# A change to a kernel

A Trainium2 kernel in Tile for eight cores. Each change is traced through the code before it is run; then its result is given, and at the end why.

## The inputs

From the reference program:

~~~python
D_MODEL = 2048
BATCH = 1
SEQ = 256
DEPTH = 1
CHUNK = 64
MIX_WIDTH = D_MODEL
CONV_CH = MIX_WIDTH // 2
SSM_CH = MIX_WIDTH - CONV_CH
CONV_WIDTH = 31
SSM_GROUP_WIDTH = 16
SSM_GROUPS = SSM_CH // SSM_GROUP_WIDTH
SSM_STATE = 64
IN_COLS = 2 * CONV_CH + 2 * SSM_CH
N_GROUPS = 4
EXPERTS_PER_GROUP = 8
TOP_K = 2
D_EXPERT = 512
EPS = 1e-6
kernel_name = 'hymba_conformer_s5_hmoe_trunk'
~~~

## The kernel

This version passes the check below. Parts that the changes do not touch are left out, as marked.

~~~python
import numpy as np
import ml_dtypes
import concourse.bass as bass
import concourse.tile as tile
from concourse import mybir
BF = mybir.dt.bfloat16
F32 = mybir.dt.float32
ALU = mybir.AluOpType
AF = mybir.ActivationFunctionType
AX = mybir.AxisListType
RG = [list(range(8))]
ALL8 = ("core_a", "core_b", "hbm")
EPS = 1e-6
MAGIC = 12582912.0
HOOK = None
def input_shard_spec():
    return {
        "conv_w": (None, None, ALL8),
        "conv_b": (None, ALL8),
        "conv_ln_g": (None, ALL8),
        "conv_ln_b": (None, ALL8),
        "ssm_a_re": (None, ALL8, None),
# ... lines 23 to 35 left out
def _const_table():
    q = np.arange(128)
    ident = np.eye(128)
    upper = (q[:, None] < q[None, :]).astype(np.float32)
    ones = np.ones((128, 128))
    same_i = (q[:, None] % 16 == q[None, :] % 16).astype(np.float32)
    gmask = ((q[:, None] // 64) == ((q[None, :] % 32) // 16)).astype(np.float32)
    iota = np.tile(np.arange(256)[None, :], (128, 1))
    e2 = np.zeros((128, 128))
    e2[64:80] = (q[:16, None] // 2) == (q[None, :] // 16)
    e8 = np.zeros((128, 128))
    e8[64:72] = q[:8, None] == (q[None, :] // 16)
    return np.concatenate(
        [ident, upper, ones, same_i, gmask, e2, e8, iota], axis=1
    ).astype(ml_dtypes.bfloat16)
def kernel(tc, ins, outs):
    nc = tc.nc
    V, S, T, G, SP = nc.vector, nc.scalar, nc.tensor, nc.gpsimd, nc.sync
    pid = nc.partition_id()
    out = outs[0]
    def dump(name, ap):
        if HOOK is not None:
            HOOK(nc, name, ap)
    stream = []
    def wload(o, i, depth=3):
        d = SP.dma_start(out=o, in_=i)
        if len(stream) >= depth:
            tc.add_manual_dep(
                d.ins,
                stream[-depth].ins.name,
                mybir.DependencyInfo(mybir.DependencyClass.Sync, mybir.DependencyReason.DATA),
                reason="stream window",
            )
        stream.append(d)
        return d
    with (
        tc.tile_pool(name="big", bufs=1) as big,
        tc.tile_pool(name="mo", bufs=1) as mo,
        tc.tile_pool(name="mid", bufs=1) as mid,
        tc.tile_pool(name="ps", bufs=1, space=bass.MemoryType.PSUM) as pp,
    ):
        K1 = 1024
        where = {}
        def put(pool, base, items):
            off = base
            for nm, kb in items:
                where[nm] = (pool, int(off))
                off += int(kb * 1024)
            return off
        put(big, 96.25 * K1, [("tab", 8), ("magT", 4), ("pa", 4), ("pb", 4), ("pc", 4), ("pd", 4), ("st1", 2), ("BT", 1), ("bb", 0.75)])
        where["bm1"] = (big, int(122 * K1))
        put(big, 80 * K1, [("g2row", 1)])
        put(big, 72 * K1, [("rre", 4), ("rim", 4)])
        for a, b in (("rnd", "pa"), ("junk", "pb"), ("diag", "pc"), ("q1", "pa"), ("q2", "pb"), ("q3", "pc"), ("q4", "pd"), ("bm0", "pd")):
            where[a] = where[b]
        put(mo, 0, [("wo", 8), ("Y", 16), ("XG", 8), ("LG", 2.5), ("dg", 8)])
        where["ypart"] = where["wo"]
        where["xg"] = where["dg"]
        put(mo, 8 * K1, [("sgm0", 2), ("sgm1", 2), ("hm0", 1), ("hm1", 1), ("hmT", 2), ("yE0", 2), ("yE1", 2), ("Sel", 1), ("SelW", 1), ("SWT", 1)])
        end = put(mo, 42.5 * K1, [("zp", 1.25), ("zz", 2), ("u", 1), ("gt", 1), ("sgt", 1), ("valB", 1), ("th", 1), ("yv", 1), ("gt2", 1), ("ys4", 1), ("yc2", 1), ("yhs", 1), ("yhc", 1), ("vr", 2)])
        end = max(end, put(mo, 42.5 * K1, [("xoT", 1), ("t1", 2), ("t2", 2), ("x1T", 2), ("x1gT", 2), ("sqx", 2), ("x1t", 2)]))
        end = max(end, put(mo, 42.5 * K1, [("ysl", 8), ("O", 8)]))
        end = put(mo, end, [("x1F", 2)])
        put(mo, 34.5 * K1, [("rB0", 1), ("rB1", 1), ("rb0", 1), ("rb1", 1), ("x1gb", 1), ("x1gt", 1)])
        where["stq1"] = where["th"]
        where["stq0"] = where["valB"]
        where["x2"] = where["sgm0"]
        where["sq2"] = where["sgm1"]
        where["of"] = where["hm0"]
        def at(shape, dt, name):
            pool, off = where[name]
            return pool.tile(shape, dt, name=name, offset=off)
        def bank(i, shape, dt=F32, name=None):
            return pp.tile(shape, dt, tag=f"bank{i}", name=name or f"bank{i}")
        sched = tc.manual_schedule(engines={mybir.EngineType.PE, mybir.EngineType.DVE, mybir.EngineType.Activation, mybir.EngineType.Pool, mybir.EngineType.SP})
        sched.__enter__()
        ct = mid.tile([46, 128], BF, name="ct")
        SP.dma_start(out=ct[0:16, :], in_=ins["c"][0].rearrange("(k p) -> k p", p=128))
        cst_d = nc.inline_tensor(_const_table(), name="cst_table")
        cst = mid.tile([128, 7 * 128 + 256], BF, name="cst")
        SP.dma_start(out=cst[:], in_=cst_d[:, :])
        ident, upper, ones, same_i, gmask, e2, e8 = [cst[:, 128 * i : 128 * (i + 1)] for i in range(7)]
        iota = cst[:, 896:1152]
        b6 = ins["b_ada"][0].rearrange("(m d) -> m d", m=6)
        ada6 = ins["w_ada"][0].rearrange("(k p) (m d) -> p k m d", p=128, m=6)
        def load_ada(m, kb):
            t = big.tile([128, 16, 256], BF, name=f"wada{m}", offset=int(kb * K1))
            for hh in range(2):
                wload(t[:, 8 * hh : 8 * hh + 8, :], ada6[:, 8 * hh : 8 * hh + 8, m, bass.ds(pid * 256, 256)])
            return t
        rta = mid.tile([8, 128], BF, name="rta")
        rt = mid.tile([37, 128], BF, name="rt")
        ldr = mid.tile([1, 8], BF, name="ldr")
        bts = mid.tile([128, 2, 4, 16], BF, name="bts")
        cts = mid.tile([128, 2, 2, 64], BF, name="cts")
        fr = mid.tile([72, 2, 256], BF, name="fr")
        RWb = mid.tile([128, 2, 36], BF, name="RWb")
        brow = mid.tile([1, 36], BF, name="brow")
        xo = mid.tile([128, 2, 256], BF, name="xo")
        xt = big.tile([128, 2, 2048], BF, name="xt", offset=64 * K1)
# ... lines 136 to 151 left out
        small += [
            (xo[:], xs[:, :, bass.ds(pid * 256, 256)]),
            (fr[64:72, 0, :], ins["final_norm_g"][:].rearrange("(r c) -> r c", r=8)),
            (fr[64:72, 1, :], b6[5].rearrange("(r c) -> r c", r=8)),
            (RWb[:, :, 0:4], ins["router_group_w"][0, bass.ds(pid * 256, 256), :].rearrange("(b p) g -> p b g", p=128)),
        ]
        for g in range(4):
            small.append((RWb[:, :, 4 + 8 * g : 12 + 8 * g], ins["router_expert_w"][0, g, bass.ds(pid * 256, 256), :].rearrange("(b p) e -> p b e", p=128)))
        small += [
            (brow[:, 0:4], ins["router_group_b"][:, :]),
            (brow[:, 4:36], ins["router_expert_b"][:, :, :].rearrange("o g e -> o (g e)")),
        ]
        def some_small(n):
            for o, i in small[:n]:
                SP.dma_start(out=o, in_=i)
            del small[:n]
        for b in range(2):
            wload(xt[:, b, :], xs[:, b, :])
        wada = [load_ada(0, 16)]
# ... lines 171 to 173 left out
        win = big.tile([128, 16, 3, 128], BF, name="win", offset=0)
        win3 = big.tile([128, 16, 128], BF, name="win3", offset=64 * K1)
# ... lines 176 to 182 left out
        wo = at([128, 16, 256], BF, "wo")
# ... lines 184 to 187 left out
        nhalf = mid.tile([128, 1], F32, name="nhalf")
        G.memset(nhalf[:], -0.5)
        def rsq(o, i):
            G.tensor_tensor(o, i, nhalf[:].to_broadcast([128, i.shape[-1]]), ALU.pow)
        identf = mid.tile([128, 128], F32, name="identf")
        V.tensor_copy(identf[:], ident)
        onesf = mid.tile([128, 128], F32, name="onesf")
        V.memset(onesf[:], 1.0)
        samef = mid.tile([128, 128], F32, name="samef")
        V.tensor_copy(samef[:], same_i)
        e2f = mid.tile([80, 128], F32, name="e2f")
        V.tensor_copy(e2f[64:80, :], e2[64:80, :])
        ev1 = mid.tile([128, 8, 4], F32, name="ev1")
        EV = mid.tile([128, 512], F32, name="EV")
        ev2 = EV[0:8, :]
        evq = EV[32:40, :].rearrange("r (i t) -> r i t", i=2)
        evg2 = EV[64:80, 0:256]
        evk = EV[96:104, 0:36]
        evsh = mid.tile([128, 8, 2], F32, name="evsh")
        Y = at([128, 2, 8, 512], BF, "Y")
        XG = at([128, 8, 512], BF, "XG")
        LG = at([128, 8, 74], F32, "LG")
        x1F = at([128, 2, 256], F32, "x1F")
        cctx = tc.collective(
            replica_groups=RG,
            shared_outs=[ev1[:], ev2, evsh[:], evg2, evk, evq, Y[:], XG[:], LG[:], x1F[:]],
            sems=8,
        )
        cc = cctx.__enter__()
        def bcast(sem, pairs, acquire, **kw):
            inc = 0
            for o, i, pat in pairs:
                inc += cc.remote_dma_broadcast_einops(o, i, remote_sem=cc.sems[sem], repeat=pat, **kw)
            cc.wait_inc(cc.sems[sem], inc, acquire=acquire)
        psc = bank(7, [128, 16], BF, "psc")
        T.transpose(psc[:], ct[0:16, :], ident[0:16, 0:16])
        cT = mid.tile([128, 46], F32, name="cT")
        V.tensor_copy(cT[:, 0:16], psc[:])
        th16 = mid.tile([128, 16], F32, name="th16")
# ... lines 227 to 229 left out
        chl = mid.tile([128, 16, 2], BF, name="chl")
        V.tensor_copy(chl[:, :, 0], th16[:])
        V.tensor_sub(chl[:, :, 1], th16[:], chl[:, :, 0])
        def colmods(ps, m):
            for b in range(2):
                for k in range(16):
                    T.matmul(ps[:, b, :], wada[m][:, k, 128 * b : 128 * b + 128], chl[:, k, :], start=k == 0, stop=k == 15)
        mods = mid.tile([128, 5, 2], F32, name="mods")
        psq = bank(7, [128, 8], BF, "psq")
        T.transpose(psq[:], rta[:], ident[0:8, 0:8])
        pra = mid.tile([128, 8], F32, name="pra")
        V.tensor_copy(pra[:], psq[:])
        psl = bank(7, [128, 8], F32, "psl")
        T.matmul(psl[:], ones[0:1, :], ldr[:], start=True, stop=True)
        sm = mid.tile([128, 24, 4], F32, name="sm")
        ldt, dtv, lr, li, mag, f0, cs, sn, nr, ni, den, fre, fim, t0, t1, t2 = [sm[:, i, :] for i in range(16)]
# ... lines 246 to 263 left out
        bcol = cT[:, 16:28].rearrange("p (b m) -> p m b", b=2)
        n2g = cT[:, 44:46]
        magT = at([128, 4, 256], F32, "magT")
# ... lines 267 to 269 left out
        ssx = mid.tile([128, 2], F32, name="ssx")
# ... lines 271 to 273 left out
        tab = at([128, 2, 4, 256], F32, "tab")
# ... lines 275 to 281 left out
        xT = big.tile([128, 16, 256], BF, name="xT", offset=72 * K1)
# ... lines 283 to 289 left out
        S.activation(cosT, sinT, AF.Sin, scale=3.1415925)
        S.activation(sinT, sinT, AF.Sin, scale=6.283185)
        S.activation(cosT, cosT, AF.Square)
        warm = mid.tile([128, 1], F32, name="warm")
# ... lines 294 to 317 left out
        bb = at([128, 3, 4, 16], F32, "bb")
        def fb(ap):
            return ap.unsqueeze(2).to_broadcast([128, 4, 16])
        G.tensor_tensor(bb[:, 0], bts[:, 0], fb(fre), ALU.mult)
# ... lines 322 to 328 left out
        rb = mid.tile([128, 256], F32, name="rb")
        V.tensor_copy(rb[:], psr[:])
        V.tensor_copy(cts[:, :, 1, :], cts[:, :, 0, :])
        CT = mid.tile([128, 3, 128], F32, name="CT")
# ... lines 333 to 342 left out
        pr_ = mid.tile([128, 37], F32, name="pr_")
        V.tensor_copy(pr_[:], psrt[:])
        dg = at([128, 31, 128], BF, "dg")
        prh = mid.tile([128, 31], F32, name="prh")
        V.tensor_scalar(prh[:], pr_[:, 0:31], 0.5, None, ALU.mult)
        zp = at([128, 2, 286], BF, "zp")
        V.memset(zp[:, :, 0:30], 0.0)
        gsc = mid.tile([128, 2], F32, name="gsc")
        V.tensor_scalar(gsc[:, 0:1], pr_[:, 34:35], 0.5, None, ALU.mult)
        V.tensor_scalar(gsc[:, 1:2], pr_[:, 35:36], 0.25, None, ALU.mult)
        gs = mid.tile([128, 16], F32, name="gs")
# ... lines 354 to 356 left out
        hT = big.tile([128, 16, 2, 258], BF, name="hT", offset=80 * K1)
# ... lines 358 to 360 left out
        psp = [bank(i, [128, 257], F32, f"psp{i}") for i in range(4)]
        def pmm(f, k):
            for a in range(2):
                T.matmul(psp[f][:], (win3[:, k, :] if f == 3 else win[:, k, f, :]), hT[:, k, a, 0:257], start=k == 0 and a == 0, stop=k == 15 and a == 1)
# ... lines 365 to 369 left out
        bp = mid.tile([128, 4], F32, name="bp")
        gm4 = gmask.rearrange("p (b g h) -> p b g h", b=4, g=2)
        bm2 = [at([128, 4, 2, 16], F32, f"bm{i}") for i in range(2)]
        BT = at([128, 2, 128], F32, "BT")
# ... lines 374 to 380 left out
        for k in range(16, 31):
            S.activation(dg[:, k, :], ident, AF.Copy, scale=prh[:, k : k + 1])
        def pbias(f, scale=None):
            if scale is None:
                V.tensor_copy(bp[:, f : f + 1], psp[f][:, 256:257])
            else:
                V.tensor_scalar(bp[:, f : f + 1], psp[f][:, 256:257], scale, None, ALU.mult)
            return bp[:, f : f + 1]
# ... lines 389 to 401 left out
        pa = at([128, 1024], F32, "pa")
        pb = at([128, 1024], F32, "pb")
        pc_ = at([128, 1024], F32, "pc")
        pd = at([128, 1024], F32, "pd")
        def prod(b):
            cl = slice(256 * b, 256 * b + 256)
            br, bi = bu[b][:, 0, :], bu[b][:, 1, :]
            V.tensor_tensor(pa[:, cl], cosT[:, cl], br, ALU.mult)
            V.tensor_tensor(pb[:, cl], sinT[:, cl], bi, ALU.mult)
            G.tensor_tensor(pa[:, cl], pa[:, cl], pb[:, cl], ALU.add)
            V.tensor_tensor(pc_[:, cl], cosT[:, cl], bi, ALU.mult)
            V.tensor_tensor(pd[:, cl], sinT[:, cl], br, ALU.mult)
            G.tensor_tensor(pc_[:, cl], pc_[:, cl], pd[:, cl], ALU.subtract)
        prod(0)
        valB = at([128, 256], F32, "valB")
# ... lines 417 to 419 left out
        th = at([128, 256], F32, "th")
# ... lines 421 to 428 left out
        for k in range(31):
            for a in range(2):
                T.matmul(psz[:], dg[:, k, :], zp[:, a, k : k + 256], start=k == 0 and a == 0, stop=k == 30 and a == 1)
        for k in range(6, 16):
            pmm(3, k)
        psm3 = bank(4, [128, 3, 2, 2], F32, "psm3")
        for m in range(3):
            colmods(psm3[:, m], 2 + m)
        psg2 = bank(5, [2, 256], F32, "psg2")
        for k in range(16):
            T.matmul(psg2[:], chl[:, k, :], wada[5][:, k, :], start=k == 0, stop=k == 15)
        xoT = at([128, 2, 256], BF, "xoT")
        psx = bank(6, [128, 2, 2, 128], BF, "psx")
        for c in range(2):
            for b in range(2):
                T.transpose(psx[:, c, b, :], xo[:, b, 128 * c : 128 * c + 128], ident)
        S.copy(xoT[:], psx[:].rearrange("p c b t -> p c (b t)"))
        zz = at([128, 2, 256], F32, "zz")
        S.activation(zz[:, 0, :], psz[:], AF.Identity, bias=pr_[:, 31:32])
        S.activation(zz[:, 1, :], psz[:], AF.Square, bias=pr_[:, 31:32])
        dump("zc", zz[:, 0, :])
        pss = bank(2, [1, 512], F32, "pss")
        T.matmul(pss[:], onesf[:, 0:1], zz[:].rearrange("p a t -> p (a t)"), start=True, stop=True)
        st1 = at([1, 512], F32, "st1")
        S.copy(st1[:], pss[:])
        bcast(1, [(ev2, st1[:], "R p f -> S (R p) f")], [ev2])
        g2row = at([2, 256], F32, "g2row")
        S.copy(g2row[:], psg2[:])
# ... lines 457 to 466 left out
        sgt = at([128, 256], F32, "sgt")
        V.tensor_tensor(sgt[:], psp[3][:, 0:256], rb[:], ALU.mult)
        S.activation(sgt[:], sgt[:], AF.Tanh, scale=0.5, bias=pbias(3, 0.5))
        psy = bank(1, [128, 256], F32, "psy")
        for n, (i, j) in enumerate(((0, 0), (1, 2), (2, 1), (3, 1))):
            for b in range(4):
                sl = slice(32 * b, 32 * b + 32)
                T.matmul(psy[sl, :], CT[:, j, sl], q[i][:, 256 * b : 256 * b + 256], start=n == 0, stop=n == 3, tile_position=(0, 32 * b))
        def row_stats(ps, lhs_rows, n, base):
            for j in range(n):
                T.matmul(ps[:, j : j + 1], lhs_rows[:, 128 * j : 128 * j + 128], onesf[base : base + 8, 0:1], start=True, stop=True, tile_position=(base, 0))
        def spread(ps, dgt, vals, n):
            V.tensor_tensor(dgt[:], identf[:].unsqueeze(1).to_broadcast([128, n, 128]), vals.unsqueeze(2).to_broadcast([128, n, 128]), ALU.mult)
            T.matmul(ps[:], onesf[:], dgt[:].rearrange("p a t -> p (a t)"), start=True, stop=True)
        psn1 = bank(2, [128, 4], F32, "psn1")
        row_stats(psn1, ev2, 4, 0)
        ms = mid.tile([128, 4], F32, name="ms")
        msq = mid.tile([128, 2], F32, name="msq")
        V.tensor_scalar(ms[:], psn1[:], 1.0 / 1024, None, ALU.mult)
        V.tensor_mul(msq[:], ms[:, 0:2], ms[:, 0:2])
        V.scalar_tensor_tensor(msq[:], ms[:, 2:4], EPS, msq[:], ALU.add, ALU.subtract)
        rsq(ms[:, 2:4], msq[:])
        V.scalar_tensor_tensor(ms[:, 0:2], ms[:, 0:2], -1.0, ms[:, 2:4], ALU.mult, ALU.mult)
        yv = at([128, 256], F32, "yv")
        V.scalar_tensor_tensor(yv[:], u[:], pr_[:, 36:37], psy[:], ALU.mult, ALU.add)
        dump("yv", yv[:])
        gt = at([128, 256], F32, "gt")
        V.tensor_tensor(gt[:], yv[:], yv[:], ALU.mult)
        V.tensor_scalar(gt[:], gt[:], 0.044715, 1.0, ALU.mult, ALU.add)
        V.tensor_tensor(gt[:], gt[:], yv[:], ALU.mult)
        S.activation(gt[:], gt[:], AF.Tanh, scale=0.7978845608028654)
        dgm = at([128, 4, 128], F32, "vr")
        psB = bank(2, [128, 512], F32, "psB")
        spread(psB, dgm, ms[:], 4)
        V.tensor_tensor(mods[:, 2:5], psm3[:, :, :, 0], bcol[:, 2:5], ALU.add)
        V.tensor_tensor(mods[:, 2:5], mods[:, 2:5], psm3[:, :, :, 1], ALU.add)
        gate1, sh2, sc2 = [mods[:, 2 + i, :] for i in range(3)]
        V.scalar_tensor_tensor(gt[:], gt[:], 1.0, yv[:], ALU.add, ALU.mult)
        ys4 = at([128, 256], F32, "ys4")
        V.scalar_tensor_tensor(ys4[:], sgt[:], 1.0, gt[:], ALU.add, ALU.mult)
        dump("ys", ys4[:])
        def send_half(i, y, hlname, sqname, sem):
            hl = at([128, 2, 256], BF, hlname)
            sq = at([128, 256], F32, sqname)
            S.activation(hl[:, 0, :], y[:], AF.Copy, scale=gsc[:, i : i + 1])
            V.scalar_tensor_tensor(hl[:, 1, :], y[:], gsc[:, i : i + 1], hl[:, 0, :], ALU.mult, ALU.subtract)
            S.activation(sq[:], y[:], AF.Square, scale=(0.5, 0.25)[i])
            ps = bank(7, [1, 256], F32, "psq2")
            T.matmul(ps[:], onesf[:, 0:1], sq[:], start=True, stop=True)
            st = at([1, 256], F32, f"stq{i}")
            V.tensor_copy(st[:], ps[:])
            bcast(
                sem,
                [(Y[:, i], hl[:].rearrange("p a t -> p (a t)"), "R p f -> S p R f"), (evq[:, i, :], st[:], "R p f -> S (R p) f")],
                [Y[:, i], evq[:, i, :]],
            )
        send_half(1, ys4, "yhs", "gt2", 2)
        V.tensor_tensor(zz[:, 0, :], zz[:, 0, :], psB[:, 256:512], ALU.mult)
        V.tensor_tensor(zz[:, 0, :], zz[:, 0, :], psB[:, 0:256], ALU.add)
        V.tensor_scalar(zz[:, 0, :], zz[:, 0, :], pr_[:, 32:33], pr_[:, 33:34], ALU.mult, ALU.add)
        S.activation(zz[:, 1, :], zz[:, 0, :], AF.Tanh, scale=0.5)
        yc2 = at([128, 256], F32, "yc2")
        V.scalar_tensor_tensor(yc2[:], zz[:, 1, :], 1.0, zz[:, 0, :], ALU.add, ALU.mult)
        dump("yc", yc2[:])
        send_half(0, yc2, "yhc", "gt2", 3)
        g2c = mid.tile([128, 2], F32, name="g2c")
        V.scalar_tensor_tensor(g2c[:], sc2, 1.0, n2g, ALU.add, ALU.mult)
        RWf = mid.tile([128, 2, 36], F32, name="RWf")
        V.tensor_copy(RWf[:], RWb[:])
        psk = bank(5, [1, 36], F32, "psk")
        for c in range(2):
            T.matmul(psk[:], sh2[:, c : c + 1], RWf[:, c, :], start=c == 0, stop=c == 1)
        krow = mid.tile([1, 36], F32, name="krow")
        V.scalar_tensor_tensor(krow[:], brow[:], 0.125, psk[:], ALU.mult, ALU.add)
        bcast(
            4,
            [
                (evsh[:], sh2, "R p f -> S p R f"),
                (evg2, g2row[:], "R p f -> S (R p) f"),
                (evk, krow[:], "R p f -> S (R p) f"),
            ],
            [evsh[:], evg2, evk],
        )
        t12 = [None, None]
        def out_half(i):
            psn2 = bank(6, [128, 2], F32, "psn2")
            row_stats(psn2, EV[32:40, 256 * i : 256 * i + 256], 2, 32)
            rc = mid.tile([128, 2], F32, name=f"rc{i}")
            V.tensor_scalar(rc[:], psn2[:], 1.0 / 1024, EPS, ALU.mult, ALU.add)
            rsq(rc[:], rc[:])
            psB2 = bank(4 + i, [128, 256], F32, "psB2")
            dgr = at([128, 2, 128], F32, f"rB{i}")
            spread(psB2, dgr, rc[:], 2)
            rB = at([128, 256], F32, f"rb{i}")
            S.copy(rB[:], psB2[:])
            acc = bank(2 + i, [128, 2, 256], F32, "acc")
            for c in range(2):
                for k in range(8):
                    for a in range(2):
                        T.matmul(acc[:, c, :], wo[:, 8 * i + k, 128 * c : 128 * c + 128], Y[:, i, k, 256 * a : 256 * a + 256], start=k == 0 and a == 0, stop=k == 7 and a == 1)
            t12[i] = at([128, 2, 256], F32, "t2" if i else "t1")
            V.tensor_tensor(t12[i][:], acc[:], rB[:].unsqueeze(1).to_broadcast([128, 2, 256]), ALU.mult)
        out_half(1)
        psf = bank(0, [128, 2, 256], F32, "psf")
        T.matmul(psf[:].rearrange("p m c -> p (m c)"), e8[64:72, :], fr[64:72].rearrange("r m c -> r (m c)"), start=True, stop=False, tile_position=(64, 0))
        T.matmul(psf[:, 1, :], e2f[64:80, :], evg2, start=False, stop=True, tile_position=(64, 0))
        gfg2 = mid.tile([128, 2, 256], F32, name="gfg2")
        S.copy(gfg2[:], psf[:])
        gfF, gate2F = gfg2[:, 0, :], gfg2[:, 1, :]
        psk2 = bank(0, [128, 36], F32, "psk2")
        T.matmul(psk2[:], onesf[96:104, :], evk, start=True, stop=True, tile_position=(96, 0))
        kB = mid.tile([128, 36], F32, name="kB")
        V.tensor_copy(kB[:], psk2[:])
        out_half(0)
        V.tensor_tensor(t12[0][:], t12[0][:], t12[1][:], ALU.add)
        x1T = at([128, 2, 256], F32, "x1T")
        sqx = at([128, 2, 256], BF, "sqx")
        x1gl = at([128, 2, 256], BF, "x1gT")
        x1gb = at([128, 2, 256], BF, "x1gb")
        for c in range(2):
            V.scalar_tensor_tensor(x1T[:, c, :], t12[0][:, c, :], gate1[:, c : c + 1], xoT[:, c, :], ALU.mult, ALU.add)
            S.activation(x1gb[:, c, :], x1T[:, c, :], AF.Copy, scale=g2c[:, c : c + 1])
            V.scalar_tensor_tensor(x1gl[:, c, :], x1T[:, c, :], g2c[:, c : c + 1], x1gb[:, c, :], ALU.mult, ALU.subtract)
        S.activation(sqx[:], x1T[:], AF.Square)
        dump("x1T", x1T[:])
# ... lines 592 to 600 left out
        lgo = mid.tile([128, 74], F32, name="lgo")
# ... lines 602 to 607 left out
        x1gt = at([128, 512], BF, "x1gt")
        S.copy(x1gt[:], psxg[:].rearrange("p b c t -> p (b c t)"))
        bcast(6, [(XG[:], x1gt[:], "R p f -> S p R f")], [XG[:]])
        psx1 = bank(6, [128, 2, 2, 128], F32, "psx1")
        for b in range(2):
            for c in range(2):
                T.transpose(psx1[:, b, c, :], x1T[:, c, 128 * b : 128 * b + 128], identf[:])
        x1t = at([128, 512], F32, "x1t")
        S.copy(x1t[:], psx1[:].rearrange("p b c t -> p (b c t)"))
        inc = cc.remote_dma_broadcast_einops(x1F[:].rearrange("p b c -> p (b c)"), x1t[:], remote_sem=cc.sems[7], rearrange="R (S i) f -> S (R i) f", sizes={"i": 16})
        cc.wait_inc(cc.sems[7], inc, acquire=[x1F[:]])
        cctx.__exit__(None, None, None)
        dump("x1F", x1F[:])
        wg, wu = {}, {}
        def load_gu(src, g, slot, nm):
            t = big.tile([128, 16, 512], BF, name=nm, offset=16 * K1 * slot)
            sv = src[0, g, 0].rearrange("(k p) f -> p k f", p=128)
            for qq in range(4):
                wload(t[:, 4 * qq : 4 * qq + 4, :], sv[:, 4 * qq : 4 * qq + 4, :])
            return t
# ... lines 628 to 635 left out
        lgs = mid.tile([128, 2, 37], F32, name="lgs")
        V.tensor_reduce(out=lgs[:].rearrange("p b e -> p (b e)"), in_=LG[:].rearrange("p r f -> p f r"), axis=AX.X, op=ALU.add)
        rs2 = mid.tile([128, 2], F32, name="rs2")
        V.tensor_scalar(rs2[:], lgs[:, :, 36], 1.0 / 2048, EPS, ALU.mult, ALU.add)
        rsq(rs2[:], rs2[:])
        lg = mid.tile([128, 2, 36], F32, name="lg")
# ... lines 642 to 644 left out
        sc = mid.tile([128, 2, 64], F32, name="sc")
        desc = mid.tile([128, 8], F32, name="desc")
        V.tensor_scalar(desc[:], iota[:, 0:8], -1.0, 9.0, ALU.mult, ALU.add)
        def first_max(v, n, mx, eq, key):
            V.tensor_reduce(out=mx, in_=v, axis=AX.X, op=ALU.max)
            V.tensor_tensor(eq, v, mx.to_broadcast([128, 2, n]), ALU.is_equal)
            V.tensor_tensor(eq, eq, desc[:, 0:n].unsqueeze(1).to_broadcast([128, 2, n]), ALU.mult)
            V.tensor_reduce(out=key, in_=eq, axis=AX.X, op=ALU.max)
            V.tensor_tensor(eq, eq, key.to_broadcast([128, 2, n]), ALU.is_equal)
# ... lines 654 to 660 left out
        V.tensor_reduce(out=gsum, in_=gexp, axis=AX.X, op=ALU.add)
        me = mid.tile([128, 2, 4, 8], F32, name="me")
        for b in range(2):
            V.tensor_tensor(me[:, b], lg[:, b, 4:36].rearrange("p (g e) -> p g e", g=4), gone[:, b].unsqueeze(2).to_broadcast([128, 4, 8]), ALU.mult)
        V.tensor_reduce(out=esel, in_=me[:].rearrange("p b g e -> p b e g"), axis=AX.X, op=ALU.add)
# ... lines 666 to 679 left out
        cw = mid.tile([128, 2, 4], F32, name="cw")
        mk = mid.tile([128, 2, 4], F32, name="mk")
        mkr = mid.tile([128, 2, 4], F32, name="mkr")
        mkb = mid.tile([128, 2, 4], BF, name="mkb")
# ... lines 684 to 687 left out
        NS = 64
# ... lines 689 to 692 left out
        pos = mid.tile([128, 2, 4], F32, name="pos")
# ... lines 694 to 702 left out
        xg = at([128, 16, 4 * NS], BF, "xg")
        XGv = XG[:].rearrange("p r (b c) -> p r b c", b=2)
        for k2i in range(8):
            pg = bank(k2i % 4, [128, 2, 4 * NS], F32, "pg")
            for kk in range(2):
                for b in range(2):
                    T.matmul(pg[:, kk, :], XGv[:, k2i, b, 128 * kk : 128 * kk + 128], Sel[:, b].rearrange("p g s -> p (g s)"), start=b == 0, stop=b == 1)
            V.tensor_scalar(xg[:, 2 * k2i, :], pg[:, 0, :], evsh[:, k2i, 0:1], None, ALU.add)
            S.activation(xg[:, 2 * k2i + 1, :], pg[:, 1, :], AF.Identity, bias=evsh[:, k2i, 1:2])
# ... lines 712 to 715 left out
        SWT = at([128, 2, 2, 128], BF, "SWT")
# ... lines 717 to 743 left out
        ysl = at([128, 8, 2, 256], BF, "ysl")
        O = at([128, 2, 2048], BF, "O")
        wdv = ins["exp_w_down"][0, :, 0].rearrange("g (k p) c -> p g k c", p=128)
        wd = []
        for j in range(4):
            t = big.tile([128, 4, 4, 512], BF, name=f"wd{j}", offset=16 * K1 * j)
# ... lines 750 to 754 left out
        for j in range(4):
# ... lines 756 to 774 left out
            for b in range(2):
# ... lines 776 to 784 left out
                )
            cc.wait_inc(cc.sems[j], inc, acquire=[ysl[32 * j : 32 * j + 32]])
        pyf = bank(4, [128, 2, 256], F32, "pyf")
        for r in range(8):
# ... lines 789 to 791 left out
        ss3 = mid.tile([128, 2], F32, name="ss3")
# ... lines 793 to 798 left out
        rs3 = mid.tile([128, 2], F32, name="rs3")
# ... lines 800 to 809 left out
        S.dma_start(out=ov[:, 1, :], in_=O[:, 1, :])
        sched.__exit__(None, None, None)
~~~

## The check

Each version is built for the chip and then run in the instruction-level simulator with its race detector on. The run must end, and the outputs must be finite and agree with the reference within bounds. A version can fail by a data race, a semaphore race, a deadlock, NaN or inf, wrong values, a read of memory that it has not written, or a refusal by the build. The simulator fills memory that was never written with NaN and refuses most reads of bytes that still belong to an earlier tile. Tile gives a tile its slot at its first write; tiles of one tag take their slots in the order in which the code first writes them, while other ready work may be reordered; a deadlock over slots is found when the kernel is built. The race detector takes semaphore waits and drains, with what follows from them, as order. Queue order serves between TensorE's matmuls and transposes, except in the row-tile case below; on another engine it does not order a compute instruction's write after an earlier compute instruction's read, whatever the distance. It also counts as data races, when nothing orders them, two engines on one PSUM bank and 32-partition quadrant, reads included; two matmuls from different row tiles of one tiling mode into one bank and quadrant; and two Pool instructions in which different Q7 cores both read or both write the same 16 partitions, the cores being counted from each operand's start partition. A wait on an engine's compute instruction covers its earlier compute instructions. Most reads of SBUF or PSUM bytes last written under another tensor's name are refused, padding included.

## Change 1, to the kernel above

~~~diff
--- before.py
+++ after.py
@@ -41,12 +41,10 @@
     same_i = (q[:, None] % 16 == q[None, :] % 16).astype(np.float32)
     gmask = ((q[:, None] // 64) == ((q[None, :] % 32) // 16)).astype(np.float32)
     iota = np.tile(np.arange(256)[None, :], (128, 1))
-    e2 = np.zeros((128, 128))
-    e2[64:80] = (q[:16, None] // 2) == (q[None, :] // 16)
     e8 = np.zeros((128, 128))
     e8[64:72] = q[:8, None] == (q[None, :] // 16)
     return np.concatenate(
-        [ident, upper, ones, same_i, gmask, e2, e8, iota], axis=1
+        [ident, upper, ones, same_i, gmask, e8, iota], axis=1
     ).astype(ml_dtypes.bfloat16)
 def kernel(tc, ins, outs):
     nc = tc.nc
@@ -82,23 +80,20 @@
                 where[nm] = (pool, int(off))
                 off += int(kb * 1024)
             return off
-        put(big, 96.25 * K1, [("tab", 8), ("magT", 4), ("pa", 4), ("pb", 4), ("pc", 4), ("pd", 4), ("st1", 2), ("BT", 1), ("bb", 0.75)])
+        put(big, 96.25 * K1, [("tab", 8), ("magT", 4), ("pa", 4), ("pb", 4), ("pc", 4), ("pd", 4), ("BT", 1), ("bb", 0.75)])
         where["bm1"] = (big, int(122 * K1))
-        put(big, 80 * K1, [("g2row", 1)])
         put(big, 72 * K1, [("rre", 4), ("rim", 4)])
         for a, b in (("rnd", "pa"), ("junk", "pb"), ("diag", "pc"), ("q1", "pa"), ("q2", "pb"), ("q3", "pc"), ("q4", "pd"), ("bm0", "pd")):
             where[a] = where[b]
-        put(mo, 0, [("wo", 8), ("Y", 16), ("XG", 8), ("LG", 2.5), ("dg", 8)])
+        put(mo, 0, [("wo", 8), ("Y", 16.25), ("XG", 8), ("LG", 2.5), ("dg", 8)])
         where["ypart"] = where["wo"]
         where["xg"] = where["dg"]
         put(mo, 8 * K1, [("sgm0", 2), ("sgm1", 2), ("hm0", 1), ("hm1", 1), ("hmT", 2), ("yE0", 2), ("yE1", 2), ("Sel", 1), ("SelW", 1), ("SWT", 1)])
-        end = put(mo, 42.5 * K1, [("zp", 1.25), ("zz", 2), ("u", 1), ("gt", 1), ("sgt", 1), ("valB", 1), ("th", 1), ("yv", 1), ("gt2", 1), ("ys4", 1), ("yc2", 1), ("yhs", 1), ("yhc", 1), ("vr", 2)])
-        end = max(end, put(mo, 42.5 * K1, [("xoT", 1), ("t1", 2), ("t2", 2), ("x1T", 2), ("x1gT", 2), ("sqx", 2), ("x1t", 2)]))
-        end = max(end, put(mo, 42.5 * K1, [("ysl", 8), ("O", 8)]))
+        end = put(mo, 42.75 * K1, [("zp", 1.25), ("zz", 2), ("u", 1), ("gt", 1), ("sgt", 1), ("valB", 1), ("th", 1), ("yv", 1), ("gt2", 1), ("ys4", 1), ("yc2", 1), ("yhs", 1.125), ("yhc", 1.125), ("vr", 2)])
+        end = max(end, put(mo, 42.75 * K1, [("xoT", 1), ("t1", 2), ("t2", 2), ("x1T", 2), ("x1gT", 2), ("sqx", 2), ("x1t", 2)]))
+        end = max(end, put(mo, 42.75 * K1, [("ysl", 8), ("O", 8)]))
         end = put(mo, end, [("x1F", 2)])
-        put(mo, 34.5 * K1, [("rB0", 1), ("rB1", 1), ("rb0", 1), ("rb1", 1), ("x1gb", 1), ("x1gt", 1)])
-        where["stq1"] = where["th"]
-        where["stq0"] = where["valB"]
+        put(mo, 34.75 * K1, [("rB0", 1), ("rB1", 1), ("rg0", 2), ("rg1", 2), ("x1gb", 1), ("x1gt", 1)])
         where["x2"] = where["sgm0"]
         where["sq2"] = where["sgm1"]
         where["of"] = where["hm0"]
@@ -112,10 +107,10 @@
         ct = mid.tile([46, 128], BF, name="ct")
         SP.dma_start(out=ct[0:16, :], in_=ins["c"][0].rearrange("(k p) -> k p", p=128))
         cst_d = nc.inline_tensor(_const_table(), name="cst_table")
-        cst = mid.tile([128, 7 * 128 + 256], BF, name="cst")
+        cst = mid.tile([128, 6 * 128 + 256], BF, name="cst")
         SP.dma_start(out=cst[:], in_=cst_d[:, :])
-        ident, upper, ones, same_i, gmask, e2, e8 = [cst[:, 128 * i : 128 * (i + 1)] for i in range(7)]
-        iota = cst[:, 896:1152]
+        ident, upper, ones, same_i, gmask, e8 = [cst[:, 128 * i : 128 * (i + 1)] for i in range(6)]
+        iota = cst[:, 768:1024]
         b6 = ins["b_ada"][0].rearrange("(m d) -> m d", m=6)
         ada6 = ins["w_ada"][0].rearrange("(k p) (m d) -> p k m d", p=128, m=6)
         def load_ada(m, kb):
@@ -128,9 +123,9 @@
         ldr = mid.tile([1, 8], BF, name="ldr")
         bts = mid.tile([128, 2, 4, 16], BF, name="bts")
         cts = mid.tile([128, 2, 2, 64], BF, name="cts")
-        fr = mid.tile([72, 2, 256], BF, name="fr")
+        fr = mid.tile([72, 256], BF, name="fr")
         RWb = mid.tile([128, 2, 36], BF, name="RWb")
-        brow = mid.tile([1, 36], BF, name="brow")
+        brc = mid.tile([36, 1], BF, name="brc")
         xo = mid.tile([128, 2, 256], BF, name="xo")
         xt = big.tile([128, 2, 2048], BF, name="xt", offset=64 * K1)
         xs = ins["x"][0].rearrange("(b p) d -> p b d", p=128)
@@ -151,15 +146,14 @@
             small.append((rt[31 + i : 32 + i, :], ins[nm][:, :]))
         small += [
             (xo[:], xs[:, :, bass.ds(pid * 256, 256)]),
-            (fr[64:72, 0, :], ins["final_norm_g"][:].rearrange("(r c) -> r c", r=8)),
-            (fr[64:72, 1, :], b6[5].rearrange("(r c) -> r c", r=8)),
+            (fr[64:72, :], ins["final_norm_g"][:].rearrange("(r c) -> r c", r=8)),
             (RWb[:, :, 0:4], ins["router_group_w"][0, bass.ds(pid * 256, 256), :].rearrange("(b p) g -> p b g", p=128)),
         ]
         for g in range(4):
             small.append((RWb[:, :, 4 + 8 * g : 12 + 8 * g], ins["router_expert_w"][0, g, bass.ds(pid * 256, 256), :].rearrange("(b p) e -> p b e", p=128)))
         small += [
-            (brow[:, 0:4], ins["router_group_b"][:, :]),
-            (brow[:, 4:36], ins["router_expert_b"][:, :, :].rearrange("o g e -> o (g e)")),
+            (brc[0:4, :], ins["router_group_b"][:, :].rearrange("o g -> g o")),
+            (brc[4:36, :], ins["router_expert_b"][:, :, :].rearrange("o g e -> (g e) o")),
         ]
         def some_small(n):
             for o, i in small[:n]:
@@ -195,22 +189,17 @@
         V.memset(onesf[:], 1.0)
         samef = mid.tile([128, 128], F32, name="samef")
         V.tensor_copy(samef[:], same_i)
-        e2f = mid.tile([80, 128], F32, name="e2f")
-        V.tensor_copy(e2f[64:80, :], e2[64:80, :])
         ev1 = mid.tile([128, 8, 4], F32, name="ev1")
-        EV = mid.tile([128, 512], F32, name="EV")
-        ev2 = EV[0:8, :]
-        evq = EV[32:40, :].rearrange("r (i t) -> r i t", i=2)
-        evg2 = EV[64:80, 0:256]
-        evk = EV[96:104, 0:36]
-        evsh = mid.tile([128, 8, 2], F32, name="evsh")
-        Y = at([128, 2, 8, 512], BF, "Y")
+        ev2 = mid.tile([128, 8, 4], F32, name="ev2")
+        ev4 = mid.tile([128, 8, 5], F32, name="ev4")
+        Yf = at([128, 2, 8, 258], F32, "Y")
+        Y = [Yf[:, i].bitcast(BF) for i in range(2)]
         XG = at([128, 8, 512], BF, "XG")
         LG = at([128, 8, 74], F32, "LG")
         x1F = at([128, 2, 256], F32, "x1F")
         cctx = tc.collective(
             replica_groups=RG,
-            shared_outs=[ev1[:], ev2, evsh[:], evg2, evk, evq, Y[:], XG[:], LG[:], x1F[:]],
+            shared_outs=[ev1[:], ev2[:], ev4[:], Yf[:], XG[:], LG[:], x1F[:]],
             sems=8,
         )
         cc = cctx.__enter__()
@@ -234,7 +223,7 @@
             for b in range(2):
                 for k in range(16):
                     T.matmul(ps[:, b, :], wada[m][:, k, 128 * b : 128 * b + 128], chl[:, k, :], start=k == 0, stop=k == 15)
-        mods = mid.tile([128, 5, 2], F32, name="mods")
+        mods = mid.tile([128, 6, 2], F32, name="mods")
         psq = bank(7, [128, 8], BF, "psq")
         T.transpose(psq[:], rta[:], ident[0:8, 0:8])
         pra = mid.tile([128, 8], F32, name="pra")
@@ -429,31 +418,12 @@
         for k in range(31):
             for a in range(2):
                 T.matmul(psz[:], dg[:, k, :], zp[:, a, k : k + 256], start=k == 0 and a == 0, stop=k == 30 and a == 1)
-        for k in range(6, 16):
+        for k in range(6, 11):
             pmm(3, k)
-        psm3 = bank(4, [128, 3, 2, 2], F32, "psm3")
-        for m in range(3):
-            colmods(psm3[:, m], 2 + m)
-        psg2 = bank(5, [2, 256], F32, "psg2")
-        for k in range(16):
-            T.matmul(psg2[:], chl[:, k, :], wada[5][:, k, :], start=k == 0, stop=k == 15)
-        xoT = at([128, 2, 256], BF, "xoT")
-        psx = bank(6, [128, 2, 2, 128], BF, "psx")
-        for c in range(2):
-            for b in range(2):
-                T.transpose(psx[:, c, b, :], xo[:, b, 128 * c : 128 * c + 128], ident)
-        S.copy(xoT[:], psx[:].rearrange("p c b t -> p c (b t)"))
         zz = at([128, 2, 256], F32, "zz")
         S.activation(zz[:, 0, :], psz[:], AF.Identity, bias=pr_[:, 31:32])
         S.activation(zz[:, 1, :], psz[:], AF.Square, bias=pr_[:, 31:32])
         dump("zc", zz[:, 0, :])
-        pss = bank(2, [1, 512], F32, "pss")
-        T.matmul(pss[:], onesf[:, 0:1], zz[:].rearrange("p a t -> p (a t)"), start=True, stop=True)
-        st1 = at([1, 512], F32, "st1")
-        S.copy(st1[:], pss[:])
-        bcast(1, [(ev2, st1[:], "R p f -> S (R p) f")], [ev2])
-        g2row = at([2, 256], F32, "g2row")
-        S.copy(g2row[:], psg2[:])
         rre = at([128, 1024], F32, "rre")
         rim = at([128, 1024], F32, "rim")
         mgf = magT[:].rearrange("p b t -> p (b t)")
@@ -464,29 +434,42 @@
         G.tensor_tensor(q[2][:], sinT, rre[:], ALU.mult)
         V.tensor_tensor(q[1][:], sinT, rim[:], ALU.mult)
         V.tensor_tensor(q[3][:], cosT, rim[:], ALU.mult)
+        pss = bank(1, [128, 4], F32, "pss")
+        for i in range(2):
+            for b in range(2):
+                T.matmul(pss[:, 2 * i + b : 2 * i + b + 1], zz[:, i, 128 * b : 128 * b + 128], onesf[:, 0:1], start=True, stop=True)
+        st1 = mid.tile([128, 4], F32, name="st1")
+        S.copy(st1[:], pss[:])
+        bcast(1, [(ev2[:], st1[:], "R p f -> S p R f")], [ev2[:]])
+        for k in range(11, 16):
+            pmm(3, k)
         sgt = at([128, 256], F32, "sgt")
         V.tensor_tensor(sgt[:], psp[3][:, 0:256], rb[:], ALU.mult)
         S.activation(sgt[:], sgt[:], AF.Tanh, scale=0.5, bias=pbias(3, 0.5))
-        psy = bank(1, [128, 256], F32, "psy")
+        psm4 = bank(6, [128, 4, 2, 2], F32, "psm4")
+        for m in range(4):
+            colmods(psm4[:, m], 2 + m)
+        psy = bank(4, [128, 256], F32, "psy")
         for n, (i, j) in enumerate(((0, 0), (1, 2), (2, 1), (3, 1))):
             for b in range(4):
                 sl = slice(32 * b, 32 * b + 32)
                 T.matmul(psy[sl, :], CT[:, j, sl], q[i][:, 256 * b : 256 * b + 256], start=n == 0, stop=n == 3, tile_position=(0, 32 * b))
-        def row_stats(ps, lhs_rows, n, base):
-            for j in range(n):
-                T.matmul(ps[:, j : j + 1], lhs_rows[:, 128 * j : 128 * j + 128], onesf[base : base + 8, 0:1], start=True, stop=True, tile_position=(base, 0))
+        xoT = at([128, 2, 256], BF, "xoT")
+        psx = bank(6, [128, 2, 2, 128], BF, "psx")
+        for c in range(2):
+            for b in range(2):
+                T.transpose(psx[:, c, b, :], xo[:, b, 128 * c : 128 * c + 128], ident)
+        S.copy(xoT[:], psx[:].rearrange("p c b t -> p c (b t)"))
         def spread(ps, dgt, vals, n):
             V.tensor_tensor(dgt[:], identf[:].unsqueeze(1).to_broadcast([128, n, 128]), vals.unsqueeze(2).to_broadcast([128, n, 128]), ALU.mult)
             T.matmul(ps[:], onesf[:], dgt[:].rearrange("p a t -> p (a t)"), start=True, stop=True)
-        psn1 = bank(2, [128, 4], F32, "psn1")
-        row_stats(psn1, ev2, 4, 0)
         ms = mid.tile([128, 4], F32, name="ms")
         msq = mid.tile([128, 2], F32, name="msq")
-        V.tensor_scalar(ms[:], psn1[:], 1.0 / 1024, None, ALU.mult)
+        V.tensor_reduce(out=ms[:], in_=ev2[:].rearrange("p r f -> p f r"), axis=AX.X, op=ALU.add)
+        V.tensor_scalar(ms[:], ms[:], 1.0 / 1024, None, ALU.mult)
         V.tensor_mul(msq[:], ms[:, 0:2], ms[:, 0:2])
         V.scalar_tensor_tensor(msq[:], ms[:, 2:4], EPS, msq[:], ALU.add, ALU.subtract)
         rsq(ms[:, 2:4], msq[:])
-        V.scalar_tensor_tensor(ms[:, 0:2], ms[:, 0:2], -1.0, ms[:, 2:4], ALU.mult, ALU.mult)
         yv = at([128, 256], F32, "yv")
         V.scalar_tensor_tensor(yv[:], u[:], pr_[:, 36:37], psy[:], ALU.mult, ALU.add)
         dump("yv", yv[:])
@@ -495,32 +478,42 @@
         V.tensor_scalar(gt[:], gt[:], 0.044715, 1.0, ALU.mult, ALU.add)
         V.tensor_tensor(gt[:], gt[:], yv[:], ALU.mult)
         S.activation(gt[:], gt[:], AF.Tanh, scale=0.7978845608028654)
+        V.scalar_tensor_tensor(ms[:, 0:2], ms[:, 0:2], -1.0, ms[:, 2:4], ALU.mult, ALU.mult)
         dgm = at([128, 4, 128], F32, "vr")
-        psB = bank(2, [128, 512], F32, "psB")
+        psB = bank(5, [128, 512], F32, "psB")
         spread(psB, dgm, ms[:], 4)
-        V.tensor_tensor(mods[:, 2:5], psm3[:, :, :, 0], bcol[:, 2:5], ALU.add)
-        V.tensor_tensor(mods[:, 2:5], mods[:, 2:5], psm3[:, :, :, 1], ALU.add)
-        gate1, sh2, sc2 = [mods[:, 2 + i, :] for i in range(3)]
+        V.tensor_tensor(mods[:, 2:6], psm4[:, :, :, 0], bcol[:, 2:6], ALU.add)
+        V.tensor_tensor(mods[:, 2:6], mods[:, 2:6], psm4[:, :, :, 1], ALU.add)
+        gate1, sh2, sc2, gate2 = [mods[:, 2 + i, :] for i in range(4)]
+        g2c = mid.tile([128, 2], F32, name="g2c")
+        V.scalar_tensor_tensor(g2c[:], sc2, 1.0, n2g, ALU.add, ALU.mult)
+        RWf = mid.tile([128, 2, 36], F32, name="RWf")
+        V.tensor_copy(RWf[:], RWb[:])
+        pay = mid.tile([128, 5], F32, name="pay")
+        V.memset(pay[:], 0.0)
+        V.tensor_copy(pay[:, 0:2], sh2)
+        V.tensor_copy(pay[:, 2:4], gate2)
         V.scalar_tensor_tensor(gt[:], gt[:], 1.0, yv[:], ALU.add, ALU.mult)
         ys4 = at([128, 256], F32, "ys4")
         V.scalar_tensor_tensor(ys4[:], sgt[:], 1.0, gt[:], ALU.add, ALU.mult)
         dump("ys", ys4[:])
         def send_half(i, y, hlname, sqname, sem):
-            hl = at([128, 2, 256], BF, hlname)
+            hlf = at([128, 258], F32, hlname)
+            hl = hlf[:].bitcast(BF)
             sq = at([128, 256], F32, sqname)
-            S.activation(hl[:, 0, :], y[:], AF.Copy, scale=gsc[:, i : i + 1])
-            V.scalar_tensor_tensor(hl[:, 1, :], y[:], gsc[:, i : i + 1], hl[:, 0, :], ALU.mult, ALU.subtract)
+            S.activation(hl[:, 0:256], y[:], AF.Copy, scale=gsc[:, i : i + 1])
             S.activation(sq[:], y[:], AF.Square, scale=(0.5, 0.25)[i])
-            ps = bank(7, [1, 256], F32, "psq2")
-            T.matmul(ps[:], onesf[:, 0:1], sq[:], start=True, stop=True)
-            st = at([1, 256], F32, f"stq{i}")
-            V.tensor_copy(st[:], ps[:])
-            bcast(
-                sem,
-                [(Y[:, i], hl[:].rearrange("p a t -> p (a t)"), "R p f -> S p R f"), (evq[:, i, :], st[:], "R p f -> S (R p) f")],
-                [Y[:, i], evq[:, i, :]],
-            )
+            V.scalar_tensor_tensor(hl[:, 256:512], y[:], gsc[:, i : i + 1], hl[:, 0:256], ALU.mult, ALU.subtract)
+            ps = bank(7, [128, 2], F32, "psq2")
+            for b in range(2):
+                T.matmul(ps[:, b : b + 1], sq[:, 128 * b : 128 * b + 128], onesf[:, 0:1], start=True, stop=True)
+            V.tensor_copy(hlf[:, 256:258], ps[:])
+            bcast(sem, [(Yf[:, i], hlf[:], "R p f -> S p R f")], [Yf[:, i]])
         send_half(1, ys4, "yhs", "gt2", 2)
+        psk = bank(6, [36, 1], F32, "psk")
+        for c in range(2):
+            T.matmul(psk[:], RWf[:, c, :], sh2[:, c : c + 1], start=c == 0, stop=c == 1)
+        V.tensor_copy(pay[0:36, 4:5], psk[:])
         V.tensor_tensor(zz[:, 0, :], zz[:, 0, :], psB[:, 256:512], ALU.mult)
         V.tensor_tensor(zz[:, 0, :], zz[:, 0, :], psB[:, 0:256], ALU.add)
         V.tensor_scalar(zz[:, 0, :], zz[:, 0, :], pr_[:, 32:33], pr_[:, 33:34], ALU.mult, ALU.add)
@@ -528,63 +521,44 @@
         yc2 = at([128, 256], F32, "yc2")
         V.scalar_tensor_tensor(yc2[:], zz[:, 1, :], 1.0, zz[:, 0, :], ALU.add, ALU.mult)
         dump("yc", yc2[:])
-        send_half(0, yc2, "yhc", "gt2", 3)
-        g2c = mid.tile([128, 2], F32, name="g2c")
-        V.scalar_tensor_tensor(g2c[:], sc2, 1.0, n2g, ALU.add, ALU.mult)
-        RWf = mid.tile([128, 2, 36], F32, name="RWf")
-        V.tensor_copy(RWf[:], RWb[:])
-        psk = bank(5, [1, 36], F32, "psk")
+        send_half(0, yc2, "yhc", "zz", 3)
+        bcast(4, [(ev4[:], pay[:], "R p f -> S p R f")], [ev4[:]])
+        rg = [None, None]
+        acc = [None, None]
+        def half_scale(i):
+            sums = mid.tile([128, 2], F32, name=f"sums{i}")
+            V.tensor_reduce(out=sums[:], in_=Yf[:, i, :, 256:258].rearrange("p r b -> p b r"), axis=AX.X, op=ALU.add)
+            V.tensor_scalar(sums[:], sums[:], 1.0 / 1024, EPS, ALU.mult, ALU.add)
+            rsq(sums[:], sums[:])
+            psB2 = bank(i, [128, 256], F32, "psB2")
+            dgr = at([128, 2, 128], F32, f"rB{i}")
+            spread(psB2, dgr, sums[:], 2)
+            rg[i] = at([128, 2, 256], F32, f"rg{i}")
+            for c in range(2):
+                S.activation(rg[i][:, c, :], psB2[:], AF.Copy, scale=gate1[:, c : c + 1])
+        def half_mm(i, c):
+            if c == 0:
+                acc[i] = bank(2 + i, [128, 2, 256], F32, "acc")
+            for k in range(8):
+                for a in range(2):
+                    T.matmul(acc[i][:, c, :], wo[:, 8 * i + k, 128 * c : 128 * c + 128], Y[i][:, k, 256 * a : 256 * a + 256], start=k == 0 and a == 0, stop=k == 7 and a == 1)
+        half_mm(1, 0)
+        half_scale(1)
+        half_mm(1, 1)
+        base = at([128, 2, 256], F32, "t2")
+        V.tensor_tensor(base[:], acc[1][:], rg[1][:], ALU.mult)
+        V.tensor_tensor(base[:], base[:], xoT[:], ALU.add)
+        half_mm(0, 0)
+        half_scale(0)
+        half_mm(0, 1)
+        x1T = at([128, 2, 256], F32, "x1T")
         for c in range(2):
-            T.matmul(psk[:], sh2[:, c : c + 1], RWf[:, c, :], start=c == 0, stop=c == 1)
-        krow = mid.tile([1, 36], F32, name="krow")
-        V.scalar_tensor_tensor(krow[:], brow[:], 0.125, psk[:], ALU.mult, ALU.add)
-        bcast(
-            4,
-            [
-                (evsh[:], sh2, "R p f -> S p R f"),
-                (evg2, g2row[:], "R p f -> S (R p) f"),
-                (evk, krow[:], "R p f -> S (R p) f"),
-            ],
-            [evsh[:], evg2, evk],
-        )
-        t12 = [None, None]
-        def out_half(i):
-            psn2 = bank(6, [128, 2], F32, "psn2")
-            row_stats(psn2, EV[32:40, 256 * i : 256 * i + 256], 2, 32)
-            rc = mid.tile([128, 2], F32, name=f"rc{i}")
-            V.tensor_scalar(rc[:], psn2[:], 1.0 / 1024, EPS, ALU.mult, ALU.add)
-            rsq(rc[:], rc[:])
-            psB2 = bank(4 + i, [128, 256], F32, "psB2")
-            dgr = at([128, 2, 128], F32, f"rB{i}")
-            spread(psB2, dgr, rc[:], 2)
-            rB = at([128, 256], F32, f"rb{i}")
-            S.copy(rB[:], psB2[:])
-            acc = bank(2 + i, [128, 2, 256], F32, "acc")
-            for c in range(2):
-                for k in range(8):
-                    for a in range(2):
-                        T.matmul(acc[:, c, :], wo[:, 8 * i + k, 128 * c : 128 * c + 128], Y[:, i, k, 256 * a : 256 * a + 256], start=k == 0 and a == 0, stop=k == 7 and a == 1)
-            t12[i] = at([128, 2, 256], F32, "t2" if i else "t1")
-            V.tensor_tensor(t12[i][:], acc[:], rB[:].unsqueeze(1).to_broadcast([128, 2, 256]), ALU.mult)
-        out_half(1)
-        psf = bank(0, [128, 2, 256], F32, "psf")
-        T.matmul(psf[:].rearrange("p m c -> p (m c)"), e8[64:72, :], fr[64:72].rearrange("r m c -> r (m c)"), start=True, stop=False, tile_position=(64, 0))
-        T.matmul(psf[:, 1, :], e2f[64:80, :], evg2, start=False, stop=True, tile_position=(64, 0))
-        gfg2 = mid.tile([128, 2, 256], F32, name="gfg2")
-        S.copy(gfg2[:], psf[:])
-        gfF, gate2F = gfg2[:, 0, :], gfg2[:, 1, :]
-        psk2 = bank(0, [128, 36], F32, "psk2")
-        T.matmul(psk2[:], onesf[96:104, :], evk, start=True, stop=True, tile_position=(96, 0))
-        kB = mid.tile([128, 36], F32, name="kB")
-        V.tensor_copy(kB[:], psk2[:])
-        out_half(0)
-        V.tensor_tensor(t12[0][:], t12[0][:], t12[1][:], ALU.add)
-        x1T = at([128, 2, 256], F32, "x1T")
+            V.tensor_tensor(x1T[:, c, :], acc[0][:, c, :], rg[0][:, c, :], ALU.mult)
+            V.tensor_tensor(x1T[:, c, :], x1T[:, c, :], base[:, c, :], ALU.add)
         sqx = at([128, 2, 256], BF, "sqx")
         x1gl = at([128, 2, 256], BF, "x1gT")
         x1gb = at([128, 2, 256], BF, "x1gb")
         for c in range(2):
-            V.scalar_tensor_tensor(x1T[:, c, :], t12[0][:, c, :], gate1[:, c : c + 1], xoT[:, c, :], ALU.mult, ALU.add)
             S.activation(x1gb[:, c, :], x1T[:, c, :], AF.Copy, scale=g2c[:, c : c + 1])
             V.scalar_tensor_tensor(x1gl[:, c, :], x1T[:, c, :], g2c[:, c : c + 1], x1gb[:, c, :], ALU.mult, ALU.subtract)
         S.activation(sqx[:], x1T[:], AF.Square)
@@ -608,6 +582,24 @@
         x1gt = at([128, 512], BF, "x1gt")
         S.copy(x1gt[:], psxg[:].rearrange("p b c t -> p (b c t)"))
         bcast(6, [(XG[:], x1gt[:], "R p f -> S p R f")], [XG[:]])
+        psf = bank(7, [128, 2, 256], F32, "psf")
+        T.matmul(psf[:, 0, :], e8[64:72, :], fr[64:72], start=True, stop=True, tile_position=(64, 0))
+        gex = mid.tile([128, 8, 16], F32, name="gex")
+        for b in range(2):
+            V.tensor_copy(gex[:], ev4[:, :, 2 + b : 3 + b].to_broadcast([128, 8, 16]))
+            T.matmul(psf[:, 1, 128 * b : 128 * b + 128], gex[:].rearrange("p r i -> p (r i)"), identf[:], start=True, stop=True)
+        gfg2 = mid.tile([128, 2, 256], F32, name="gfg2")
+        S.copy(gfg2[:], psf[:])
+        gfF, gate2F = gfg2[:, 0, :], gfg2[:, 1, :]
+        kc = mid.tile([36, 1], F32, name="kc")
+        V.tensor_reduce(out=kc[:], in_=ev4[0:36, :, 4], axis=AX.X, op=ALU.add)
+        V.tensor_add(kc[:], kc[:], brc[:])
+        kd = mid.tile([36, 36], F32, name="kd")
+        V.tensor_scalar(kd[:], identf[0:36, 0:36], kc[:], None, ALU.mult)
+        psk2 = bank(7, [128, 36], F32, "psk2")
+        T.matmul(psk2[:], onesf[0:36, :], kd[:], start=True, stop=True)
+        kB = mid.tile([128, 36], F32, name="kB")
+        V.tensor_copy(kB[:], psk2[:])
         psx1 = bank(6, [128, 2, 2, 128], F32, "psx1")
         for b in range(2):
             for c in range(2):
@@ -707,8 +699,8 @@
             for kk in range(2):
                 for b in range(2):
                     T.matmul(pg[:, kk, :], XGv[:, k2i, b, 128 * kk : 128 * kk + 128], Sel[:, b].rearrange("p g s -> p (g s)"), start=b == 0, stop=b == 1)
-            V.tensor_scalar(xg[:, 2 * k2i, :], pg[:, 0, :], evsh[:, k2i, 0:1], None, ALU.add)
-            S.activation(xg[:, 2 * k2i + 1, :], pg[:, 1, :], AF.Identity, bias=evsh[:, k2i, 1:2])
+            V.tensor_scalar(xg[:, 2 * k2i, :], pg[:, 0, :], ev4[:, k2i, 0:1], None, ALU.add)
+            S.activation(xg[:, 2 * k2i + 1, :], pg[:, 1, :], AF.Identity, bias=ev4[:, k2i, 1:2])
         psS = bank(6, [128, 2, 2, 128], BF, "psS")
         for pr in range(2):
             for b in range(2):
~~~

### Trace

1. Hunks in order.
 - `_const_table`: `e2` dropped; `cst` is 6·128+256 wide, `iota` at 768.
 - Offsets: `st1` leaves `big`, so `BT` and `bb` move down 2 KiB; `g2row` goes. In `mo`, `Y` is 16.25 KiB, later bases shift by 0.25, `yhs`/`yhc` are 1.125 each, and `rg0`/`rg1` replace `rb0`/`rb1`.
 - `fr` is one row set; `brow` becomes column `brc`; `small` is one entry shorter.
 - `ev2`, `ev4` and `Yf` replace the `EV` views, `evsh` and `Y`; `shared_outs` follows.
 - `mods` has six entries; `pss` moves to bank 1; `psm4`, `psx` and `psk` sit in bank 6, `psy` in 4, `psB` in 5; `pmm(3, k)` is split at 11.
 - `send_half` packs statistics behind the data; sem 4 carries `pay`.
 - `half_scale`/`half_mm` replace `out_half`, with `psB2` in banks 0/1 and `acc` in 2/3.
 - `psf`, `gex`, `kc`, `kd` and `psk2` move after `bcast(6, …)`, in bank 7; `xg` reads `ev4`.

2. Layout of `mo`, in KiB. `wo` 0–8, `Y` 8–24.25, `XG` –32.25, `LG` –34.75, `dg` –42.75. `Yf` needs 2·8·258·4 = 16512 bytes against 16640. Overlay on `dg`: `rB0` 34.75, `rB1` 35.75, `rg0` 36.75–38.75, `rg1` –40.75, `x1gb` –41.75, `x1gt` –42.75. No pair overlaps. First list: `zp` 42.75, `zz` 44–46, `u` 46, `gt` 47, …, `yhs` 55–56.125, `yhc` –57.25, `vr` –59.25. `hlf` needs 1032 of 1152 bytes. `mo` grows 512 bytes. `mid` drops `EV` (2048), `e2f` (512), part of `fr` (512) and part of `cst` (256), and gains `gex` (512) and about 0.5 KiB of small tiles. There is no net growth.

3. Overlays in time. `xoT` (42.75–43.75) lies on `zp`; `zp` is last read by the `psz` matmuls, earlier in code. `base` (`t2`, 45.75–47.75) lies on `zz`, `u` and `gt`, all last read before `half_mm`. `send_half(0, yc2, "yhc", "zz", 3)` opens a new 1 KiB tile over `zz`. Does anything still read old `zz`? The last reader is `V.scalar_tensor_tensor(yc2[:], zz[:, 1, :], …)`, before the call; closed.

4. Could `rre`/`rim` (72–80 KiB), now written first, lie on bytes of `wada[2..5]`, which the later `colmods` still reads? The load offsets are left out. The printed neighbours (`win` from 0, `wada0` at 16, `xt` from 64) leave room for six 8 KiB tables in 16–64, but that is not proof. `win3` (64–68) and `hT` (80–96.1), read by `pmm(3, 11..15)`, do not meet 72–80.

5. First broadcast. `pss[:, 2*i+b]` = `zz[:, i, 128b..]`ᵀ · ones, a token sum per partition, in disjoint columns, each one matmul with `start=True`. By the Trainium skill's PSUM page such a start clears bits of the bank, not data, so earlier columns survive. `st1` is [128,4] and `ev2` [128,8,4] with pattern "R p f -> S p R f". Reducing over r gives `ms[:, 0:2]` sums and `2:4` squares, the order `spread` needs: `psB[:, 0:256]` is −mean·rstd and `256:512` rstd. The −1 multiply moved but still precedes `dgm`.

6. `psm4`: `for m in range(4): colmods(psm4[:, m], 2 + m)` covers m = 2..5. `bcol[:, 2:6]` exists, since 12 columns are six m by two b. The load of those rows is left out; `cT[:, 16:28]` has a place for m = 5. `mods[:, 2:6]` takes one PSUM input per instruction.

7. Bank 6 order. `psm4` is written; then `psx = bank(6, …)` is written by T.transpose; only later in code does V run `V.tensor_tensor(mods[:, 2:6], psm4[…])`. With `bufs=1`, `psx` cannot take the bank until that V read ends. Is this a cycle?
 V's work ahead of it: the `ev2` reduce (needs bcast 1, sent before `psx`), `msq`, `yv` (needs `psy`, issued on TensorE before `psx`), the three `gt` operations, the −1 multiply (needs Pool's `rsq`), then `dgm`. None needs `psx`, `S.copy(xoT…)` or a later TensorE result. S's `Tanh` of `gt` stands behind `S.copy(xoT…)`, but its V consumer `V.scalar_tensor_tensor(gt[:], gt[:], 1.0, …)` comes after the `mods` lines. The matmul into `psB` follows `psx`, and V first reads `psB` later still.
 With each engine in its own order the graph has no cycle: TensorE simply waits for V. A scheduler holding one total order over all engines would stall here; the printed code does not settle that, though `manual_schedule(engines=…)` names engines and Tile lets other ready work proceed.

8. Other banks. `pss` in 1 follows `psp[1]`, whose biases are read earlier. `psy` in 4 and `psB` in 5 are first written later than the old `psm3` and `psg2`. `psk` in 6 waits for `S.copy(xoT…)`. `acc[1]` in 3 waits for the `sgt` and `pbias(3, 0.5)` reads. `psB2` in 1 waits for `S.copy(st1…)`. Every last read precedes the new write in code; `psx` is the only inversion.

9. Packed halves. `hl = hlf[:].bitcast(BF)` has 516 elements: 0–255 high, 256–511 low; `hlf[:, 256:258]` is elements 512–515, written by V from `psq2`. All 1032 bytes are written before the send. `Y[i][:, k, 256*a : 256*a+256]` for a = 0, 1 reads exactly high and low. `Yf[:, i, :, 256:258]` reduced over r gives the token sums. Reads of half 1 do not touch half 0, still arriving. Acquires on sems 2 and 3 cover the halves.

10. Combination. `rg[i][:, c, :]` = rstd·gate1[c]; `base` = acc1·rg1 + xo; `x1T` = acc0·rg0 + `base`. This equals the old gate1·(t1+t2) + xo. S reads `psB2`, V reads `acc`: separate banks.

11. `pay`: memset first, then columns 0:2, 2:4, and rows 0:36 of column 4, so no byte stays unwritten. `psk` [36,1] = RWfᵀ·sh2 per core. `kc` sums eight cores and adds `brc` once, where the old code added an eighth per core. `kd` = diag(kc), and ones[36,128]ᵀ·kd spreads it over partitions.
 `brc` is filled by two DMAs on partitions 0–3 and 4–35, all 36 rows; their last dim has size 1.

12. `gate2F`: out[q, 128b+c] = `gex[c, q]` = `ev4[c, q//16, 2+b]`, which is column 256r+128b+c with r = q//16, the layout `e8` gives `gfF`. Bias is already in. Are there row-tile conflicts in bank 7? The first matmul uses rows 64–71, the next two all 128 rows; that is another tiling mode, so not two row tiles of one mode. `psk2` follows `S.copy(gfg2…)`. The rewrite of `gex` at b = 1 waits for TensorE's read through Tile's tracking.

13. `some_small(n)` slices, so one entry fewer only brings later loads forward; the calls are left out.

14. Weighing. Arithmetic, layouts and written ranges agree. The riskiest new access is `psx` in bank 6 ahead of `psm4`'s reader, closed by V's chain up to `V.tensor_tensor(mods[:, 2:6], psm4[…])`, which needs nothing from `psx`. A slot deadlock at the build is the leading alternative; the unseen `wada` offsets come next. The forecast is a pass.

Verdict before the run: it passes the check (chance of passing: 70 in 100).

### Result

The version passed the check.

## Why change 1 passed

A near version produced NaN or inf:

~~~text
concourse.bass_interp.WorkerFailure: Worker process crashed during simulation: 1 (exit code 1), 6 (exit code 1), 7 (exit code 1), 8 (exit code 1)
Worker 1 raised bass_rust.NonfiniteError: yhs_971 has 1 nan elements, 0.0015140503875968993%
(The other workers' errors are in this exception's `raised`, and on stderr.)
~~~

From that version to this one (the hunks that bear on the fault; 3 others are left out):

~~~diff
--- before.py
+++ after.py
@@ -193,5 +193,6 @@
         ev2 = mid.tile([128, 8, 4], F32, name="ev2")
         ev4 = mid.tile([128, 8, 5], F32, name="ev4")
-        Y = at([128, 2, 8, 516], BF, "Y")
+        Yf = at([128, 2, 8, 258], F32, "Y")
+        Y = [Yf[:, i].bitcast(BF) for i in range(2)]
         XG = at([128, 8, 512], BF, "XG")
         LG = at([128, 8, 74], F32, "LG")
@@ -498,5 +499,6 @@
         dump("ys", ys4[:])
         def send_half(i, y, hlname, sqname, sem):
-            hl = at([128, 516], BF, hlname)
+            hlf = at([128, 258], F32, hlname)
+            hl = hlf[:].bitcast(BF)
             sq = at([128, 256], F32, sqname)
             S.activation(hl[:, 0:256], y[:], AF.Copy, scale=gsc[:, i : i + 1])
@@ -506,6 +508,6 @@
             for b in range(2):
                 T.matmul(ps[:, b : b + 1], sq[:, 128 * b : 128 * b + 128], onesf[:, 0:1], start=True, stop=True)
-            V.tensor_copy(hl[:, 512:516].bitcast(F32), ps[:])
-            bcast(sem, [(Y[:, i], hl[:], "R p f -> S p R f")], [Y[:, i]])
+            V.tensor_copy(hlf[:, 256:258], ps[:])
+            bcast(sem, [(Yf[:, i], hlf[:], "R p f -> S p R f")], [Yf[:, i]])
         send_half(1, ys4, "yhs", "gt2", 2)
         psk = bank(6, [36, 1], F32, "psk")
~~~

The change packs two fp32 row statistics behind 512 bf16 values, and the type through which the packed buffer is read is where it could most easily have broken.

The near version declared `hl = at([128, 516], BF, hlname)`, wrote the sums through `hl[:, 512:516].bitcast(F32)` and sent `hl[:]` as bf16. The message reports one NaN at 0.00151405 %, and 1/(128·516) = 1/66048 is exactly that, so `yhs` was counted in bf16 elements. Bits 14 to 7 of an fp32's low half are plain mantissa bits; when all are ones, the half reads as a bf16 NaN or inf. With 128·2 = 256 sums and about one low half in 256 of that form, a hit on several workers is expected. The arithmetic itself was finite. The message does not name the instruction, but the write reads only `ps[:]`, as fp32, so it was the broadcast's read of `hl[:]` as bf16 that raised it; the count is that of the whole tile viewed as bf16.

The passing version declares `hlf = at([128, 258], F32, hlname)`, writes `hlf[:, 256:258]`, and broadcasts `hlf[:]` into `Yf[:, i]`, all fp32. Sums are then checked as fp32. A bf16 pair seen as fp32 takes its exponent from the upper bf16, so finite pairs stay finite, and the bf16 view is used only on elements 0 to 511. The deciding rule comes from the message.

On a chip. No chip run of this version is shown, and a pass in the simulator leaves that open.

The trace in hindsight. The forecast was right. Step 9 came nearest: it recounted 516 elements, 1032 bytes and the ranges 0–511 and 512–515, all correct, but tested only placement and never asked under which type the sent bytes are checked, which is what separates the two versions.

Recounted offsets, sizes and column ranges hold.

The pass settles step 7's doubt: `psx` ahead of `psm4`'s reader in bank 6 is no deadlock at the build. It also settles step 4's unseen `wada` offsets for this run. Steps 4, 8 (earlier users of the banks) and 13 rested partly on left-out lines.

To carry over. When fp32 values are packed into a buffer with bf16 data, check the type of the view through which each instruction and each transfer reads them: an fp32's low half read as bf16 can be NaN, while a pair of finite bf16 values read as fp32 stays finite.
